# A change to a kernel

A Trainium2 kernel in Tile. Each change is traced through the code before it is run; then its result is given, and at the end why.

## The inputs

From the reference program:

~~~python
D_MODEL = 2048
BATCH = 1
SEQ = 512
DEPTH = 1
CHUNK = 64
HEAD_DIM = 128
N_MIXERS = 4
HEADS_PER_MIXER = D_MODEL // (N_MIXERS * HEAD_DIM)
D_GROUP = HEADS_PER_MIXER * HEAD_DIM
D_MIX = N_MIXERS * D_GROUP
DN_CONV = 4
B_PREV_CHUNKS = 8
REL_CLIP = 256
SWA_WINDOW = 128
C_PREV_CHUNKS = SWA_WINDOW // CHUNK
C_KV_HEADS = HEADS_PER_MIXER // 2
SGU_BLOCK = 128
D_FF = ((8 * D_MODEL // 3 + 127) // 128) * 128
FFN_CONV = 3
EPS = 1e-6
IN_SPLITS = ((D_GROUP,) * 4 + (HEADS_PER_MIXER,) * 2 + (D_GROUP,) * 3
             + (D_GROUP, C_KV_HEADS * HEAD_DIM, C_KV_HEADS * HEAD_DIM) + (D_GROUP, D_GROUP))
N_IN = sum(IN_SPLITS)
kernel_name = 'hybrid_parallel_group_streaming_encoder'
_first_inputs = setup_inputs
_narrow_inputs = setup_inputs
~~~

The reference program's inputs, by name, type and shape:

~~~text
x: float32 [1, 512, 2048]
c: float32 [1, 2048]
ada_w: float32 [1, 2048, 12288]
ada_b: float32 [1, 12288]
mix_pre_g: float32 [1, 2048]
mix_post_g: float32 [1, 2048]
w_in: float32 [1, 2048, 5640]
dn_conv_w: float32 [1, 4, 1536]
dn_a_log: float32 [1, 4]
dn_dt_bias: float32 [1, 4]
dn_norm_g: float32 [1, 128]
rel_bias: float32 [1, 4, 513]
sinks: float32 [1, 4]
sgu_norm_g: float32 [1, 512]
sgu_w: float32 [1, 4, 128, 128]
sgu_b: float32 [1, 4, 128]
w_out: float32 [1, 2048, 2048]
ffn_pre_g: float32 [1, 2048]
ffn_post_g: float32 [1, 2048]
ffn_w_up: float32 [1, 2048, 11008]
ffn_conv_w: float32 [1, 3, 5504]
ffn_conv_b: float32 [1, 5504]
ffn_w_down: float32 [1, 5504, 2048]
~~~

## The kernel

This version passes the check below. Parts that the changes do not touch are left out, as marked.

~~~python
import math
from contextlib import ExitStack
import numpy as np
import concourse.bass as bass
import concourse.tile as tile
from concourse import mybir
from concourse._compat import with_exitstack
F32 = mybir.dt.float32
F32R = mybir.dt.float32r
AF = mybir.ActivationFunctionType
ALU = mybir.AluOpType
AX = mybir.AxisListType
P = 128
T = 512
NTT = T // P
D = 2048
KT = D // P
H = 4
HD = 128
FF = 5504
NFT = FF // P
UW = 1024
EPS = 1e-6
NEG = -1e30
QK = HD ** -0.5
AQ, AK, AV, AG, AB, AA = 0, 512, 1024, 1536, 2048, 2052
BQ, BK, BV, CQ, CK, CV, DU, DV = 2056, 2568, 3080, 3592, 4104, 4360, 4616, 5128
CVW = 264
SHM, SCM, GTM, SHF, SCF, GTF = (i * D for i in range(6))
NG, NP, NB = 5, 4, 10
PLAIN = list(range(2 * NG * NP, NFT))
KSTEPS = [(0, 1), (2, 3), (4, 5), (6, 7), (8, 9, 10, 11), (12, 13, 14, 15)]
def cols(a, n):
    return list(range(a, a + n))
def plan_in():
    out = []
    for s, ks in enumerate(KSTEPS):
        for key, base in (("k", AK), ("q", AQ), ("v", AV), ("g", AG)):
# ... lines 39 to 47 left out
    allk = tuple(range(KT))
    def fm(key, base, n):
        for j in range(0, n, 2):
            us = [(allk[i:i + 4], cols(base + j * P, 256)) for i in range(0, KT, 4)]
            out.append(("FM", [(key, j), (key, j + 1)], allk, None, us))
    def tm(key, base):
        us = [(allk[i:i + 2], cols(base, 512)) for i in range(0, KT, 2)]
        out.append(("TM", key, allk, None, us))
# ... lines 56 to 63 left out
def plan_out():
    order = list(range(8)) + list(range(12, 16)) + list(range(8, 12))
    return [[(tuple(order[i:i + 2]), cols(cb * 512, 512)) for i in range(0, KT, 2)] for cb in range(4)]
def cross(k, c0, c1):
    return [((k,), c0 + c1), ((k + 1,), c1 + c0)]
def plan_up():
    plain = {}
    for pr in (PLAIN[:2], PLAIN[2:]):
        w = len(pr) * P
        nk = UW // w
        plain[pr[0]] = [
            [(tuple(range(i, i + nk)), cols(half * FF + pr[0] * P, w)) for i in range(0, KT, nk)]
            for half in range(2)
        ]
    fast = []
    for p in range(2):
        for n in range(NB):
            for j in range(NP):
                fast += cross(2 * (p * NP + j), cols(n * 512, 512), cols(FF + n * 512, 512))
    return plain, fast
def plan_down():
    fast = []
    for g in range(NG):
        for np_ in range(2):
            c0, c1 = cols(np_ * 1024, 512), cols(np_ * 1024 + 512, 512)
            for j in range(NP):
                fast += cross(2 * (g * NP + j), c0, c1)
    plain = [(tuple(PLAIN[:2]), cols(cb * 512, 512)) for cb in range(4)]
    plain += [(tuple(PLAIN[2:]), cols(h * 1024, 1024)) for h in range(2)]
    return fast, plain
def plan_ada():
    first = [cols(SCM + c * 256, 256) + cols(SHM + c * 256, 256) for c in range(8)]
    gtm = [cols(GTM + c * 512, 512) for c in range(4)]
    ff = [cols(SCF + c * 256, 256) + cols(SHF + c * 256, 256) for c in range(8)]
    gtf = [cols(GTF + c * 512, 512) for c in range(4)]
    return first + gtm + ff + gtf
class Packer:
    def __init__(self):
        self.units = []
    def add(self, unit):
        self.units.append(unit)
        return len(self.units) - 1
    def pack(self, w):
        out = np.zeros((len(self.units), P, UW), w.dtype)
        wv = w.reshape(w.shape[0] // P, P, w.shape[1])
        for i, (ks, cs) in enumerate(self.units):
            c0 = np.asarray(cs)
            blk = wv[list(ks)][:, :, c0]
            out[i, :, :len(ks) * len(cs)] = blk.transpose(1, 0, 2).reshape(P, -1)
        return out
def all_plans():
    pin, pout, pup, pdn, pada = Packer(), Packer(), Packer(), Packer(), Packer()
    gin = [(k, key, ks, s, [(pin.add(u), u) for u in us]) for k, key, ks, s, us in plan_in()]
    gout = [[(pout.add(u), u) for u in us] for us in plan_out()]
    plain, fast = plan_up()
    gup = {f: [[(pup.add(u), u) for u in us] for us in halves] for f, halves in plain.items()}, [pup.add(u) for u in fast]
    fast, plain = plan_down()
    gdn = [(pdn.add(u), u) for u in plain], [pdn.add(u) for u in fast]
    gada = [[(pada.add(((2 * i, 2 * i + 1), cs))) for i in range(8)] for cs in plan_ada()]
    return (pin, gin), (pout, gout), (pup, gup), (pdn, gdn), (pada, gada)
CST = [("ident", P), ("blk", P), ("top", P), ("bot", P), ("triB", P), ("tril", P), ("tri", 64), ("neg", 64), ("strict", 64), ("offd", 64)]
CSTO, _at = {}, 0
# ... lines 126 to 128 left out
NCST = _at
COLP = [("bsc", 16), ("bsh", 16), ("preg", 16), ("bscf", 16), ("bshf", 16), ("fpreg", 16), ("cond", 16),
# ... lines 131 to 135 left out
NCOL = _at
# ... lines 137 to 154 left out
    cst = np.concatenate([d[k] for k, _ in CST], axis=1)
# ... lines 156 to 166 left out
    (pin, _), (pout, _), (pup, _), (pdn, _), (pada, _) = all_plans()
    def col(v):
        v = np.asarray(v).reshape(-1, P)
        return v.T
    ab = i["ada_b"][0]
    cw = i["dn_conv_w"][0]
    fw = i["ffn_conv_w"][0]
# ... lines 174 to 187 left out
    cst, ali, x0 = host_consts()
# ... lines 189 to 200 left out
def trunk_kernel(ctx: ExitStack, tc: tile.TileContext, a: dict, out: bass.AP):
    nc = tc.nc
    (_, gin), (_, gout), (_, gup), (_, gdn), (_, gada) = all_plans()
    def pool(name, bufs, **kw):
        return tc.tile_pool(name=name, bufs=bufs, **kw)
    cp = ctx.enter_context(pool("cp", 1))
    hold = ExitStack()
    hp = hold.enter_context(pool("hp", 1, side="right"))
    wp = ctx.enter_context(pool("wp", NHL))
    sp = ctx.enter_context(pool("sp", 12))
    pp = ctx.enter_context(pool("pp", 4, space=bass.MemoryType.PSUM))
    dp = ctx.enter_context(pool("dp", 1, space=bass.MemoryType.DRAM))
    mixing = ExitStack()
    gp = mixing.enter_context(pool("gp", 1))
    tp = mixing.enter_context(pool("tp", NT_))
    scope = [ExitStack()]
    cur = [scope[0].enter_context(pool("ma", NM))]
    def new_scope(name, n):
        scope[0].close()
        scope[0] = ExitStack()
        cur[0] = scope[0].enter_context(pool(name, n))
    uid = [0]
    def nm(s):
        uid[0] += 1
        return f"{s}{uid[0]}"
    def mt(s="m", shape=(P, 512), dt=F32):
        return cur[0].tile(list(shape), dt, tag="m", name=nm(s))
    def tt_(s="t"):
        return tp.tile([P, 512], F32, tag="t", name=nm(s))
    def st(n, s="s"):
        return sp.tile([P, n], F32, tag=f"s{n}", name=nm(s))
    def acc(s="acc"):
        return pp.tile([P, 512], F32, tag="acc", name=nm(s))
    def mx(s="mx"):
        return pp.tile([P, 512], F32, tag="mx", name=nm(s))
    V, S, G, TE = nc.vector, nc.scalar, nc.gpsimd, nc.tensor
    cst = cp.tile([P, NCST], F32, name="cst")
    cs = {n: cst[:, o:o + w] for n, (o, w) in CSTO.items()}
    ident = cs["ident"]
    colp = cp.tile([P, NCOL], F32, name="colp")
    nc.sync.dma_start(out=colp, in_=a["colp"])
    def cv(n):
        o, w = COLO[n]
        return colp[:, o:o + w]
    ones = cp.tile([P, P], F32, name="ones")
    G.memset(ones, 1.0)
    epst = cp.tile([P, 1], F32, name="epst")
    G.memset(epst, EPS)
    def bc3(ap, n):
        return ap.unsqueeze(2).broadcast_to([ap.shape[0], ap.shape[1], n])
    def rep(ap, n):
        return ap.unsqueeze(1).broadcast_to([ap.shape[0], n, ap.shape[1]])
    def v4(ap):
        return ap.rearrange("p (a b) -> p a b", a=4)
    def v2(ap):
        return ap.rearrange("p (a b) -> p a b", a=2)
    def v8(ap):
        return ap.rearrange("p (a b) -> p a b", a=8)
    def rstd(ss, n, s="r"):
        w = ss.shape[1]
        sd = st(w, s + "d")
        S.activation(sd, ss, AF.Sqrt, bias=epst, scale=1.0 / n)
        r = st(w, s)
        V.reciprocal(r, sd)
        return r, sd
    def wunit(src, nk, w, own=True):
        raw = wraw() if own else araw()
        nc.sync.dma_start(out=raw[:, :nk * w], in_=src[:, :nk * w])
        step = max(1, 512 // w)
        out_ = []
        for j in range(0, nk, step):
            m = min(step, nk - j) * w
            hi = wp.tile([P, 512], F32R, tag="hi", name=nm("hi"))
            lo = wp.tile([P, 512], F32R, tag="lo", name=nm("lo"))
            split(raw[:, j * w:j * w + m], hi[:, :m], lo[:, :m])
            out_ += [(hi[:, i * w:(i + 1) * w], lo[:, i * w:(i + 1) * w]) for i in range(min(step, nk - j))]
        return out_
    def wraw():
        return wp.tile([P, UW], F32, tag="raw", name=nm("raw"), bufs=NRAW)
    def araw():
        return gp.tile([P, UW], F32, tag="ada", name=nm("ada"), bufs=NADA)
    def split(src, hi, lo):
        S.activation(hi, src, AF.Copy)
        V.tensor_tensor(lo, src, hi, ALU.subtract)
    def mm3(o, sh, sl, mh, ml, first, last):
        TE.matmul(o, sh, mh, start=first, stop=False)
        TE.matmul(o, sh, ml, start=False, stop=False)
        TE.matmul(o, sl, mh, start=False, stop=last)
    def hslot(kt, s):
        return (hp.tile([P, 512], F32R, tag=f"hh{kt}", name=nm(s + "h")),
                hp.tile([P, 512], F32R, tag=f"hl{kt}", name=nm(s + "l")))
    cond = cp.tile([P, 16], F32, name="cond")
    tc0 = st(16)
    S.activation(tc0, cv("cond"), AF.Tanh, scale=0.5)
    V.scalar_tensor_tensor(cond, tc0, 1.0, cv("cond"), ALU.add, ALU.mult)
    V.tensor_scalar(cond, cond, 0.5, None, ALU.mult)
    bsc1 = cp.tile([P, 16], F32, name="bsc1")
    V.tensor_scalar(bsc1, cv("bsc"), 1.0, None, ALU.add)
    bscf1 = cp.tile([P, 16], F32, name="bscf1")
    V.tensor_scalar(bscf1, cv("bscf"), 1.0, None, ALU.add)
    mixing_open = [True]
    def galloc(s, dt=F32):
        if mixing_open[0]:
            return gp.tile([P, 512], dt, tag="ga", name=nm(s), bufs=NGA)
        return mt(s, dt=dt)
    def gemv_unit(accs, eng, uidx, i, wide=True):
        if wide:
            raw = araw()
            nc.sync.dma_start(out=raw, in_=a["ada"][uidx])
        for j in range(2):
            c1 = cond[:, 2 * i + j:2 * i + j + 1]
            if wide:
                src = raw[:, j * 512:(j + 1) * 512]
            else:
                src = mt("ada")
                nc.sync.dma_start(out=src, in_=a["ada"][uidx][:, j * 512:(j + 1) * 512])
            if eng not in accs:
                accs[eng] = galloc("ga")
                if eng is V:
                    V.tensor_scalar(accs[eng], src, c1, None, ALU.mult)
                else:
                    S.activation(accs[eng], src, AF.Copy, scale=c1)
            elif eng is V:
                V.scalar_tensor_tensor(accs[eng], src, c1, accs[eng], ALU.mult, ALU.add)
            else:
                S.activation(src, src, AF.Copy, scale=c1)
                G.tensor_tensor(accs[eng], accs[eng], src, ALU.add)
    def join(accs):
        ts = list(accs.values())
        if len(ts) == 2:
            V.tensor_tensor(ts[0], ts[0], ts[1], ALU.add)
        return ts[0]
    def mod_cols(ga, bs1, bsh, g, c):
        ps = mx("gps")
        for j in range(4):
            TE.matmul(ps[:, j:j + 1], ga[:, j * P:(j + 1) * P], ones[:, 0:1], start=True, stop=True)
        ca = cp.tile([P, 2], F32, name=nm("ca"))
        cb = cp.tile([P, 2], F32, name=nm("cb"))
        sl = slice(2 * c, 2 * c + 2)
        V.tensor_tensor(ca, ps[:, 0:2], bs1[:, sl], ALU.add)
        V.tensor_tensor(ca, ca, g[:, sl], ALU.mult)
        V.tensor_tensor(cb, ps[:, 2:4], bsh[:, sl], ALU.add)
        return ca, cb
    xT = []
    for kt in range(KT):
        xT.append(hp.tile([P, 512], F32, tag=f"hl{kt}", name=nm("x")))
        nc.sync.dma_start(out=xT[kt], in_=a["xT"][kt])
    def x_norm():
        ps = mx("xss")
        for kt in range(KT):
            sq = tt_("sq")
            S.activation(sq, xT[kt], AF.Square)
            TE.matmul(ps, ones, sq, start=kt == 0, stop=kt == KT - 1)
        rB = gp.tile([P, 512], F32, name="rB")
        S.activation(rB, ps, AF.Sqrt, bias=epst, scale=1.0 / D)
        V.reciprocal(rB, rB)
        return rB
    rB = x_norm()
    hh, hl = [None] * KT, [None] * KT
    def make_h(kt, ca, cb):
        h_ = gp.tile([P, 512], F32, tag="xn", name=nm("xn"), bufs=NBR)
        G.tensor_tensor(h_, xT[kt], rB, ALU.mult)
        hh[kt] = hp.tile([P, 512], F32R, tag=f"hh{kt}", name=nm("hh"))
        S.activation(hh[kt], h_, AF.Identity, bias=cb, scale=ca)
        S.activation(h_, h_, AF.Identity, bias=cb, scale=ca)
        hl[kt] = hp.tile([P, 512], F32R, tag=f"hl{kt}", name=nm("hl"))
        G.tensor_tensor(hl[kt], h_, hh[kt], ALU.subtract)
    def mod_units(c):
        accs = {}
        for i in range(8):
            yield lambda i=i: gemv_unit(accs, (G, V, G, V, G, V, G, V)[i], gada[c][i], i, c > 0)
        def fin():
            ca, cb = mod_cols(join(accs), bsc1, cv("bsh"), cv("preg"), c)
            for j in range(2):
                make_h(2 * c + j, ca[:, j:j + 1], cb[:, j:j + 1])
        yield fin
    pace = [0, 0.0]
    def between():
        pace[1] += pace[0]
        while pace[1] >= 1:
            pace[1] -= 1
            bg_step()
    def fm_group(g, evict, ws=None):
        _, keys, ks, step, us = g
        n = len(keys)
        if len(us) == 1:
            (ui, (uk, uc)) = us[0]
            if ws is None:
                ws = wunit(a["w_in"][ui], len(uk), len(uc))
            for t in range(n):
                p_ = acc()
                o = slice(t * P, (t + 1) * P)
                for j, kt in enumerate(uk):
                    mm3(p_, ws[j][0][:, o], ws[j][1][:, o], hh[kt], hl[kt], j == 0, j == len(uk) - 1)
                evict(keys[t], p_, step)
            return
        ps = None
        for n_, (ui, (uk, uc)) in enumerate(us):
            ws = wunit(a["w_in"][ui], len(uk), len(uc), n_ % 2 == 0)
            between()
            if ps is None:
                ps = [acc() for t in range(n)]
            for j, kt in enumerate(uk):
                for t in range(n):
                    o = slice(t * P, (t + 1) * P)
                    mm3(ps[t], ws[j][0][:, o], ws[j][1][:, o], hh[kt], hl[kt], kt == ks[0], kt == ks[-1])
        for t in range(n):
            evict(keys[t], ps[t], step)
    def tm_mm(p_, sh, sl, wh, wl, first, last):
        TE.matmul(p_, sh, wh, start=first, stop=False)
        TE.matmul(p_, sh, wl, start=False, stop=False)
        TE.matmul(p_, sl, wh, start=False, stop=last)
    def tm_group(g, evict):
        _, key, ks, step, us = g
        ps = None
        for n_, (ui, (uk, uc)) in enumerate(us):
            w = len(uc)
            ws = wunit(a["w_in"][ui], len(uk), w, n_ % 2 == 0)
            between()
            if ps is None:
                ps = [acc() for _ in range(NTT)]
            order = [(j, tt) for j in range(len(uk)) for tt in range(NTT)]
            if len(us) == 1:
                order = [(j, tt) for tt in range(NTT) for j in range(len(uk))]
            for j, tt in order:
                kt = uk[j]
                sl = slice(tt * P, (tt + 1) * P)
                tm_mm(ps[tt][:, :w], hh[kt][:, sl], hl[kt][:, sl], ws[j][0], ws[j][1], kt == ks[0], kt == ks[-1])
        for tt in range(NTT):
            evict(key, tt, ps[tt], step)
    std = dp.tile([30, P, 512], F32, name="std")
    STG = {"g": 0, "bv": 4, "bk": 8, "dv": 12, "ck": 16, "bq": 18, "cq": 22, "du": 26}
    cvb = gp.tile([P, 4, CVW], F32, name="cvb")
    part = {}
    def ev_early_fm(key, ps, step):
        if step == 0:
            part[key] = mt("pa")
            S.activation(part[key], ps, AF.Copy)
        else:
            V.tensor_tensor(part[key], part[key], ps, ALU.add)
        if key[0] == "g" and step == len(KSTEPS) - 1:
            t = tt_("sg")
            x_ = part.pop(key)
            S.activation(t, x_, AF.Tanh, scale=0.5)
            V.scalar_tensor_tensor(t, t, 1.0, x_, ALU.add, ALU.mult)
            nc.sync.dma_start(out=std[STG["g"] + key[1]], in_=t)
    def ev_early_tm(key, tt, ps, step):
        if step == 0:
            S.activation(cvb[:, tt, :], ps[:, :CVW], AF.Copy)
        else:
            V.tensor_tensor(cvb[:, tt, :], cvb[:, tt, :], ps[:, :CVW], ALU.add)
    early = [g for g in gin if g[3] is not None]
    late = [g for g in gin if g[3] is None]
    first = list(mod_units(0))
    for f in first[:6]:
        f()
    ui, (uk, uc) = early[0][4][0]
    w0 = wunit(a["w_in"][ui], len(uk), len(uc))
    for f in first[6:]:
        f()
    nextc = 1
    for s, ks in enumerate(KSTEPS):
        gs = [g for g in early if g[3] == s]
        fs = []
        upto = (KSTEPS[s + 1][-1] + 1) // 2 if s + 1 < len(KSTEPS) else 8
        while nextc < upto:
            fs += list(mod_units(nextc))
            nextc += 1
        for i, g in enumerate(gs):
            if g[0] == "FM":
                fm_group(g, ev_early_fm, w0 if s == i == 0 else None)
            else:
                tm_group(g, ev_early_tm)
            n = -(-len(fs) // max(1, len(gs) - 2 - i))
            for f in fs[:n]:
                f()
            fs = fs[n:]
    nc.sync.dma_start(out=cst, in_=a["cst"])
    mixd = dp.tile([KT, P, 512], F32, name="mixd")
    sfd = dp.tile([2, D], F32, name="sfd")
    fcol = []
    ones_r = cp.tile([P, P], F32R, name="ones_r")
    S.activation(ones_r, ones, AF.Copy)
    accd = dp.tile([16, P, 512], F32, name="accd")
    def bg_units(cs_):
        for c in cs_:
            accs = {}
            for i in range(8):
                yield lambda c=c, i=i, accs=accs: gemv_unit(accs, (G, V)[i % 2] if c < 20 else V, gada[c][i], i, c < 20)
            yield lambda c=c, accs=accs: nc.sync.dma_start(out=accd[c - 8], in_=join(accs))
    def rtile(s, dt=F32):
        if mixing_open[0]:
            return gp.tile([P, 512], dt, tag="xn", name=nm(s), bufs=NBR)
        return mt(s, dt=dt)
    def bg_row(c):
        ga, gh, gl = rtile("ga"), rtile("gh", F32R), rtile("gl", F32R)
        nc.sync.dma_start(out=ga, in_=accd[c - 8])
        split(ga, gh, gl)
        ps = mx("gtps")
        TE.matmul(ps, ones_r, gh, start=True, stop=False)
        TE.matmul(ps, ones_r, gl, start=False, stop=True)
        return ps
    def gate_row(c, w, o):
        ps = bg_row(c)
        gt, pg = rtile("gt"), rtile("pg")
        sl = slice(o * 512, (o + 1) * 512)
        nc.sync.dma_start(out=gt, in_=a["gtb"][:, w * D + o * 512:w * D + (o + 1) * 512].partition_broadcast(P))
        nc.sync.dma_start(out=pg, in_=a["mpg" if w == 0 else "fpg"][0:1, sl].partition_broadcast(P))
        V.tensor_tensor(gt, gt, ps, ALU.add)
        V.tensor_tensor(gt, gt, pg, ALU.mult)
        return gt
    def ff_row(c):
        ps = bg_row(c)
        row = rtile("row")[0:1, :]
        V.tensor_copy(row, ps[0:1, :])
        o = slice((c - 12) * 256, (c - 11) * 256)
        nc.sync.dma_start(out=sfd[:, o].rearrange("a (o b) -> o a b", o=1), in_=row.rearrange("p (a b) -> p a b", a=2))
    def ff_cols():
        for w, bs in ((0, bscf1), (1, cv("bshf"))):
            f = cp.tile([P, 16], F32, name=nm("fcol"))
            nc.sync.dma_start(out=f, in_=sfd[w:w + 1, :].rearrange("o (k p) -> p (o k)", p=P))
            V.tensor_tensor(f, f, bs, ALU.add)
            if w == 0:
                V.tensor_tensor(f, f, cv("fpreg"), ALU.mult)
            fcol.append(f)
    bg = bg_units(range(8, 20))
    def bg_step(n=1):
        for _ in range(n):
            f = next(bg, None)
            if f is None:
                return
            f()
    tmt = {}
    def ev_late_fm(key, ps, step):
        n_, j = key
        t = tt_("lf")
        if n_ == "du":
            S.activation(t, ps, AF.Gelu_apprx_tanh)
            V.tensor_tensor(t, t, sgo[j], ALU.mult)
            put_mix(12 + j, t)
            return
        S.activation(t, ps, AF.Copy)
        nc.sync.dma_start(out=std[STG[n_] + j], in_=t)
    def ev_late_tm(key, tt, ps, step):
        t = tt_("lt")
        S.activation(t, ps, AF.Gelu_apprx_tanh if key == "dv" else AF.Copy)
        nc.sync.dma_start(out=std[STG[key] + tt], in_=t)
    def late_groups(name, rate):
        pace[0] = rate
        for g in late:
            if (g[1][0][0] if g[0] == "FM" else g[1]) == name:
                if g[0] == "FM":
                    fm_group(g, ev_late_fm)
                else:
                    tm_group(g, ev_late_tm)
    def staged(name, j):
        t = mt("sd")
        nc.sync.dma_start(out=t, in_=std[STG[name] + j])
        return t
    smallt = cp.tile([P, 12], F32, name="smallt")
    S.dma_start(out=smallt, in_=a["small"].partition_broadcast(P))
    def conv_silu2(key, ct):
        x_ = part.pop(key)
        y = mt("cv")
        w = cv("cw")
        V.tensor_scalar(y, x_, w[:, ct * 4 + 3:ct * 4 + 4], None, ALU.mult)
        for i in (2, 1, 0):
            d = 3 - i
            V.scalar_tensor_tensor(y[:, d:], x_[:, :T - d], w[:, ct * 4 + i:ct * 4 + i + 1], y[:, d:], ALU.mult, ALU.add)
        S.activation(x_, y, AF.Tanh, scale=0.5)
        V.scalar_tensor_tensor(y, x_, 1.0, y, ALU.add, ALU.mult)
        return y
    def s16(s):
        return cp.tile([P, 16], F32, name=nm(s))
    def ht(ap):
        return ap.rearrange("p (h t) -> p t h", h=4)
    beta, la, z, e_, pz, s2_ = s16("beta"), s16("la"), st(16, "z"), st(16, "e"), st(16, "pz"), st(16, "s2")
    S.activation(ht(beta), cvb[:, :, 256:260], AF.Tanh, scale=0.5)
    V.tensor_scalar(beta, beta, 0.5, 0.5, ALU.mult, ALU.add)
    V.tensor_tensor(ht(z), cvb[:, :, 260:264], rep(smallt[:, 4:8], 4), ALU.add)
    V.scalar_tensor_tensor(e_, z, -1.0, z, ALU.mult, ALU.max)
    S.activation(e_, e_, AF.Exp, scale=-1.0)
    V.tensor_scalar(pz, e_, 2.0, None, ALU.add)
    V.reciprocal(pz, pz)
    V.tensor_tensor(e_, e_, pz, ALU.mult)
    V.tensor_tensor(s2_, e_, e_, ALU.mult)
    V.tensor_scalar(pz, s2_, 1.0 / 17, 1.0 / 15, ALU.mult, ALU.add)
    for dn in (13, 11, 9, 7, 5, 3, 1):
        V.tensor_tensor(pz, pz, s2_, ALU.mult)
        V.tensor_scalar(pz, pz, 1.0 / dn, None, ALU.add)
    V.tensor_tensor(pz, pz, e_, ALU.mult)
    V.tensor_scalar(z, z, 0.0, None, ALU.max)
    V.scalar_tensor_tensor(la, pz, 2.0, z, ALU.mult, ALU.add)
    nea = st(4)
    S.activation(nea, smallt[:, 0:4], AF.Exp)
    V.tensor_scalar(nea, nea, -1.0, None, ALU.mult)
    V.tensor_tensor(v4(la), v4(la), bc3(nea, 4), ALU.mult)
    gps = mx("g")
    TE.matmul(gps[:, 0:16], cs["triB"], la, start=True, stop=True)
    TE.matmul(gps[:, 16:32], cs["blk"], la, start=True, stop=True)
    TE.matmul(gps[:, 32:48], cs["top"], la, start=True, stop=True)
    TE.matmul(gps[:, 48:64], cs["bot"], la, start=True, stop=True)
    ng_ = s16("ng")
    V.tensor_scalar(ng_, gps[:, 0:16], -1.0, None, ALU.mult)
    kd = s16("kd")
    V.tensor_tensor(kd, gps[:, 16:32], ng_, ALU.add)
    S.activation(kd, kd, AF.Exp)
    V.tensor_tensor(kd, kd, beta, ALU.mult)
    egl = cp.tile([P, 2, 16], F32, name="egl")
    S.activation(egl.rearrange("p a b -> p (a b)"), gps[:, 32:64], AF.Exp)
    kq = [[mt("kq").rearrange("p (m s c) -> p m s c", m=2, s=4) for _ in range(2)] for _ in range(H)]
    for key, base, c_, sl in (("k", 4, 0.5, slice(1, 3)), ("q", 0, 0.5 * QK, slice(0, 4, 3))):
        ebias = cp.tile([P, 1], F32, name=nm("ebias"))
        G.memset(ebias, EPS / (c_ * c_))
        for h in range(H):
            y = conv_silu2((key, h), base + h)
            sq = mt("sq")
            S.activation(sq, y, AF.Square)
            ssp = mx("ss")
            for tt in range(NTT):
                TE.matmul(ssp[:, tt:tt + 1], sq[:, tt * P:(tt + 1) * P], ones[:, 0:1], start=True, stop=True)
            nr = st(4, "nr")
            S.activation(nr, ssp[:, 0:4], AF.Sqrt, bias=ebias, scale=0.25 / (c_ * c_))
            V.reciprocal(nr, nr)
            G.tensor_tensor(v4(sq), rep(ident, 4), bc3(nr, P), ALU.mult)
            ps = mx("nB")
            TE.matmul(ps, ones, sq, start=True, stop=True)
            for m in range(2):
                i0 = y[:, m * 256:(m + 1) * 256].rearrange("p (m s c) -> p m s c", m=2, s=2)
                i1 = ps[:, m * 256:(m + 1) * 256].rearrange("p (m s c) -> p m s c", m=2, s=2)
                V.tensor_tensor(kq[h][m][:, :, sl, :], i0, i1, ALU.mult)
    def kqc(h, n, q):
        return kq[h][n // 4][:, (n // 2) % 2, ((1, 2), (0, 3))[q][n % 2], :]
    kpr = []
    for tt in range(NTT):
        ps = mx("kT")
# ... lines 637 to 644 left out
    for tt in range(NTT):
        ps = mx("vT")
        for h in range(H):
            TE.transpose(ps[:, h * P:(h + 1) * P], vT[h][:, tt * P:(tt + 1) * P], ident)
        t = mt("vt")
        S.activation(t, ps, AF.Copy, scale=0.5)
        vtm.append(t)
    attn, ktl = [], []
    kdc = mt("kdc").rearrange("p (g c) -> p g c", g=16)
    for hp_ in range(2):
        g8 = slice(8 * hp_, 8 * hp_ + 8)
        tl = mt("tl")
        V.tensor_tensor(v8(tl), rep(cs["tri"], 8), bc3(la[:, g8], 64), ALU.mult)
        gb = mx("gB")
        TE.matmul(gb, cs["blk"], tl, start=True, stop=True)
        dec = tl
        V.tensor_tensor(v8(dec), v8(gb), rep(cs["neg"], 8), ALU.add)
        V.tensor_tensor(v8(dec), v8(dec), bc3(ng_[:, g8], 64), ALU.add)
        S.activation(dec, dec, AF.Exp)
        V.tensor_tensor(v8(dec), v8(dec), bc3(beta[:, g8], 64), ALU.mult)
        prod = []
        for q in (1, 0):
            ps = mx("kk")
            for g in range(8):
                h, tt = 2 * hp_ + g // 4, g % 4
                for e in range(2):
                    TE.matmul(ps[64 * e:64 * e + 64, g * 64:(g + 1) * 64], kqc(h, 2 * tt + e, 0), kqc(h, 2 * tt + e, q),
                              start=True, stop=True)
            prod.append(ps)
        at = mt("at")
        V.tensor_tensor(at, prod[0], dec, ALU.mult)
        attn.append(at)
        V.tensor_tensor(v8(dec), v8(dec), rep(cs["strict"], 8), ALU.mult)
        kk = mt("kk")
        V.tensor_tensor(kk, prod[1], dec, ALU.mult)
        for b in range(4):
            r = slice(32 * b, 32 * b + 32)
            c = slice((b % 2) * 32, (b % 2) * 32 + 32)
            G.tensor_copy(kdc[r, g8, :], v8(kk)[r, :, c])
        V.tensor_tensor(v8(kk), v8(kk), rep(cs["offd"], 8), ALU.mult)
        ktl.append(kk)
    kdd = dp.tile([P, 16, 32], F32, name="kdd")
    S.dma_start(out=kdd, in_=kdc)
    for h in range(H):
        tl = mt("tg")
        V.tensor_tensor(v4(tl), rep(cs["triB"], 4), bc3(la[:, 4 * h:4 * h + 4], P), ALU.mult)
        gb = mx("gF")
        TE.matmul(gb, ones, tl, start=True, stop=True)
        S.activation(tl, gb, AF.Exp)
        for m in range(2):
            i1 = tl[:, m * 256:(m + 1) * 256].rearrange("p (m s c) -> p m s c", m=2, s=2)
            for sl in (slice(0, 4, 3), slice(1, 3)):
                V.tensor_tensor(kq[h][m][:, :, sl, :], kq[h][m][:, :, sl, :], i1, ALU.mult)
    kts = [mt("kts").rearrange("p (s c) -> p s c", s=16) for _ in range(2)]
    kv_ = kdd.rearrange("(b s) g c -> b g s c", b=4)
    for half in range(2):
        for b in range(4):
            p0 = half * 64 + b * 16
            for m in range(2):
                eng = S if half == 0 else nc.sync
                eng.dma_start(out=kts[m][p0:p0 + 16], in_=kv_[b, :, m * 16:(m + 1) * 16, :])
    x0t = mt("x0")
    nc.sync.dma_start(out=x0t, in_=a["x0"])
    xv = x0t.rearrange("p (i c) -> p i c", i=32)
    tmp = mt("tmpi").rearrange("p (i c) -> p i c", i=32)
    for j in range(31):
        n = 31 - j
        V.tensor_tensor(tmp[:, :n, :], bc3(kts[j // 16][:, j % 16, j + 1:32], 16),
                        xv[:, j:j + 1, :].broadcast_to([P, n, 16]), ALU.mult)
        V.tensor_tensor(xv[:, j + 1:, :], xv[:, j + 1:, :], tmp[:, :n, :], ALU.subtract)
    xtr = mt("xtr")
    xtv = xtr.rearrange("p (c i) -> p c i", c=16)
    V.tensor_copy(xtv, x0t.rearrange("p (i c) -> p c i", i=32))
    md = dp.tile([P, 16, 32], F32, name="md")
    mtd = dp.tile([P, 16, 32], F32, name="mtd")
    mdv = md.rearrange("(b i) g c -> b g i c", b=4)
    mtv = mtd.rearrange("(b c) g i -> b g c i", b=4)
    for half in range(2):
# ... lines 723 to 728 left out
    S.dma_start(out=mc.rearrange("p (g c) -> p g c", g=16), in_=md)
# ... lines 730 to 733 left out
        for src, dst in ((mc, mbd), (mtc, mtb)):
# ... lines 735 to 752 left out
    ngc = cp.tile([P, 1], F32, name="ngc")
# ... lines 754 to 757 left out
        tt, e = n // 2, n % 2
        ro = slice(64 * e, 64 * e + 64)
        ko = slice(64 - 64 * e, 128 - 64 * e)
        def gsl(h):
            o = ((h % 2) * 4 + tt) * 64
            return slice(o, o + 64)
# ... lines 764 to 816 left out
    def put_mix(kt, t):
        nc.sync.dma_start(out=mixd[kt], in_=t)
    def softmax_norm(p_, w, den):
        rs = st(1)
        V.reciprocal(rs, den)
        V.tensor_scalar(p_[:, :w], p_[:, :w], rs, None, ALU.mult)
# ... lines 823 to 829 left out
    mv = cp.tile([P, 4, 2], F32, name="mv")
    for tt in range(NTT):
# ... lines 832 to 836 left out
    vr, _ = rstd(mv[:, :, 1], 1, "vr")
    for tt in range(NTT):
# ... lines 839 to 841 left out
    for g in range(4):
        ps = mx("sg")
        for tt in range(NTT):
            TE.matmul(ps[:, tt * P:(tt + 1) * P], tmt[("dv", tt)][:, g * P:(g + 1) * P], sgw[:, g * P:(g + 1) * P],
                      start=True, stop=True)
        t = cur[0].tile([P, 512], F32, tag="sgo", name=nm("sgo"), bufs=4)
# ... lines 848 to 850 left out
    for tt in range(NTT):
# ... lines 852 to 878 left out
        ps = mx("pv")
# ... lines 880 to 929 left out
        ps = mx("cv")
# ... lines 931 to 941 left out
    korder = [kt for _, (uk, _) in gout[0] for kt in uk]
    def load_mix(uk):
        raw = wraw()
        nc.sync.dma_start(out=raw.rearrange("p (k t) -> p k t", k=2), in_=mixd[uk[0]:uk[0] + 2].rearrange("k p t -> p k t"))
        for j, kt in enumerate(uk):
            mh[kt], ml[kt] = hslot(kt, "m")
            split(raw[:, j * 512:(j + 1) * 512], mh[kt], ml[kt])
    sy = cp.tile([P, 4, 16], F32, name="sy")
    ygd = dp.tile([NTT, 4, P, 512], F32, name="ygd")
    ygT = []
    def turn(ygs):
        for j in range(4):
            ps = mx("hT")
            for tt in range(NTT):
                TE.transpose(ps[:, tt * P:(tt + 1) * P], ygs[tt][:, j * P:(j + 1) * P], ident)
            t = mt("ygT")
            S.activation(t, ps, AF.Copy)
            ygT.append(t)
    def x_sums(cb):
        xs = []
        for tt in range(NTT):
            if tt % 2 == 0:
                xw = araw()
            xr = xw[:, tt % 2 * 512:(tt % 2 + 1) * 512]
            nc.sync.dma_start(out=xr, in_=a["x"][tt * P:(tt + 1) * P, cb * 512:(cb + 1) * 512])
            jk = galloc("jx")
            S.activation(jk, xr, AF.Square, accum_out=sy[:, 3, tt * 4 + cb:tt * 4 + cb + 1])
            xs.append(xr)
        return xs
    prev = None
    gts = [gate_row(8, 0, 0)]
    for cb in range(4):
        gt = gts.pop(0)
        ps = None
        us = gout[cb]
        ws = {}
        for n_, (ui, (uk, uc)) in enumerate(us):
# ... lines 979 to 999 left out
        for tt in range(NTT):
# ... lines 1001 to 1017 left out
    s3 = cp.tile([P, 16], F32, name="s3")
    V.reduce_sum(s3, sy.rearrange("p a (b c) -> p (a b) c", b=4), AX.X)
    r1 = cp.tile([P, 4], F32, name="r1")
# ... lines 1021 to 1026 left out
    r2, _ = rstd(s1, D, "r2")
    r12 = cp.tile([P, 4], F32, name="r12")
    def to_h2(kt, src, t):
        sc_, bi = fcol[0][:, kt:kt + 1], fcol[1][:, kt:kt + 1]
        hh[kt], hl[kt] = hslot(kt, "f")
        S.activation(hh[kt], src, AF.Identity, bias=bi, scale=sc_)
        S.activation(t, src, AF.Identity, bias=bi, scale=sc_)
        V.tensor_tensor(hl[kt], t, hh[kt], ALU.subtract)
        if kt % 2:
            p, j = divmod(kt // 2, NP)
            put_blocks(xw[0], h2d[p, :, :, j, :])
    h2d = dp.tile([2, 8, P, NP, 256], F32, name="h2d")
    actd = dp.tile([NG, 8, P, NP, 256], F32, name="actd")
    def put_blocks(q, dst):
        nc.sync.dma_start(out=dst[0:4].rearrange("i p c -> p i c"), in_=v4(q))
    def put_sums(q, s_, dst, eng):
        q, s_ = v4(q), v4(s_)
        eng.tensor_tensor(s_[:, 3, :], q[:, 1, :], q[:, 3, :], ALU.add)
        eng.tensor_tensor(s_[:, 1, :], q[:, 0, :], q[:, 1, :], ALU.subtract)
        eng.tensor_tensor(s_[:, 0, :], s_[:, 3, :], q[:, 0, :], ALU.subtract)
        eng.tensor_tensor(s_[:, 2, :], q[:, 2, :], s_[:, 0, :], ALU.subtract)
        return lambda: nc.sync.dma_start(out=dst[4:8].rearrange("i p c -> p i c"), in_=s_)
    rB2, xw = [], [None]
    def diag(r_, eng):
        dg = mt("dg")
        eng.tensor_tensor(v4(dg), rep(ident, 4), bc3(r_, P), ALU.mult)
        return dg
    def make_row(dg):
        ps = mx("rB")
        TE.matmul(ps, ones, dg, start=True, stop=True)
        t = mt("rB")
        S.activation(t, ps, AF.Copy)
        rB2.append(t)
# ... lines 1060 to 1062 left out
    for tt in range(NTT):
# ... lines 1064 to 1078 left out
        ps = mx("hT")
        j = kt - 12
        for tt in range(NTT):
# ... lines 1082 to 1091 left out
    pld = dp.tile([len(PLAIN), P, 512], F32, name="pld")
    def switch():
        scope[0].close()
        mixing.close()
        mixing_open[0] = False
        ap_[0] = ctx.enter_context(pool("ap", 1))
        scope[0] = ExitStack()
        cur[0] = scope[0].enter_context(pool("mf", NF))
    def glu(f, pa, pg, y):
        cw, cb_ = cv("fcw"), cv("fcb")
        t = mt("fa")
        S.activation(t, pa, AF.Copy, scale=cw[:, 3 * f + 2:3 * f + 3])
        V.scalar_tensor_tensor(t[:, 1:], pa[:, :T - 1], cw[:, 3 * f + 1:3 * f + 2], t[:, 1:], ALU.mult, ALU.add)
        V.scalar_tensor_tensor(t[:, 2:], pa[:, :T - 2], cw[:, 3 * f:3 * f + 1], t[:, 2:], ALU.mult, ALU.add)
        S.activation(t, t, AF.Gelu_apprx_tanh, bias=cb_[:, f:f + 1])
        V.tensor_tensor(y, t, pg, ALU.mult)
    def up_plain(pr, first=False):
        n = len(pr)
        w = n * P
        ps = [None, None]
# ... lines 1112 to 1133 left out
    STEPS = (("X", True, 0, "B11", 0, 0), ("Z", True, 2, "B21", 0, 0), ("X", False, 4, "T2", 0, 1),
# ... lines 1135 to 1138 left out
    def a_tile(src, i, load=True):
        h_, l_ = (ap_[0].tile([P, 1024], F32R, tag=f"{x}{i}", name=nm("a" + x)) for x in "hl")
        if load:
            if dn[0] is None:
                raw = cur[0].tile([P, 1024], F32, tag="ar", name=nm("ar"), bufs=4)
            else:
                raw = dn[0].tile([P, 1024], F32, tag="ar", name=nm("ar"), bufs=2)
            nc.sync.dma_start(out=raw, in_=src[STEPS[i][2]].rearrange("p j c -> p (j c)"))
            S.activation(h_, raw, AF.Copy)
            (V, G)[i % 2].tensor_tensor(l_, raw, h_, ALU.subtract)
        return h_, l_
    def draw():
        n = nraw[0] % (NRAW + NRAW1 + NRAW2)
        nraw[0] += 1
        if NRAW1 <= n < NRAW + NRAW1:
            return wraw()
        if n < NRAW1:
            return ap_[0].tile([P, UW], F32, tag="raw1", name=nm("raw"), bufs=NRAW1)
        return dn[0].tile([P, UW], F32, tag="raw2", name=nm("raw"), bufs=NRAW2)
    def t2(dt=F32):
        return dn[0].tile([P, 512], dt, tag="t2", name=nm("t2"), bufs=NP + 1)
    def dsplit(src, eng):
        if nsp[0] < 2 * NP or nsp[0] % (NHL + NHL2) < NHL:
            h_, l_ = (wp.tile([P, 512], F32R, tag=x, name=nm(x)) for x in ("hi", "lo"))
        else:
            h_, l_ = (dn[0].tile([P, 512], F32R, tag=x, name=nm(x), bufs=NHL2) for x in ("hi", "lo"))
        nsp[0] += 1
        S.activation(h_, src, AF.Copy)
        eng.tensor_tensor(l_, src, h_, ALU.subtract)
        return h_, l_
    def fast_block(A, src, units, bank, evict, after, slow=()):
        b = []
        for j in range(NP):
# ... lines 1172 to 1178 left out
        for i, (ch, fresh, _, key, half, co) in enumerate(STEPS):
# ... lines 1180 to 1205 left out
    def add_to(c, tt, co, ps, new):
        if c[tt][co] is None:
            c[tt][co] = new()
            S.activation(c[tt][co], ps, AF.Copy)
        else:
            V.tensor_tensor(c[tt][co], c[tt][co], ps, ALU.add)
    LAST = {(0, 0): 1, (1, 1): 4, (0, 1): 5, (1, 0): 6}
    up_plain(PLAIN[:2], True)
    def late_sums(p, j, new):
        q = new()
        nc.sync.dma_start(out=v4(q), in_=h2d[p, 0:4, :, j, :].rearrange("i p c -> p i c"))
        return lambda eng: put_sums(q, q, h2d[p, :, :, j, :], eng)
    def qtile():
        return cur[0].tile([P, 1024], F32, tag="q", name=nm("q"), bufs=NQ)
    for j in range(NP):
        late_sums(0, j, lambda: ap_[0].tile([P, 1024], F32, tag="raw1", name=nm("q"), bufs=NRAW1))(V)()
    up_plain(PLAIN[2:])
    A = [a_tile(h2d[0], i) for i in range(NA0)]
# ... lines 1224 to 1229 left out
    partd = dp.tile([NB, NTT, 2, P, 512], F32, name="partd")
    x1d = dp.tile([NTT, 2, P, 1024], F32, name="x1d")
    gtd = dp.tile([4, 512], F32, name="gtd")
    bg = bg_units(range(20, 24))
    def ctile():
        return cpl.tile([P, 512], F32, tag="c", name=nm("c"))
# ... lines 1236 to 1251 left out
            def after(i, p=p, n=n, c=c):
                if not p:
                    for (half, co), k in LAST.items():
                        if k == i:
                            for tt in (2 * half, 2 * half + 1):
                                nc.sync.dma_start(out=partd[n, tt, co], in_=c[tt][co])
                if not p and not n and NA0 + i < 7:
                    A.append(a_tile(h2d[0], NA0 + i))
                if n == NB - 1:
                    A[i] = a_tile((h2d[1], actd[0])[p], i)
# ... lines 1262 to 1293 left out
    def ytile():
        ny[0] += 1
        return ctile() if ny[0] <= NC else ds.tile([P, 512], F32, tag="y", name=nm("y"), bufs=16 - NC)
    for g in range(NG):
        for np_ in range(2):
            def after(i, g=g, np_=np_):
                if np_ == 1 and g + 1 < NG:
                    A[i] = a_tile(actd[g + 1], i)
# ... lines 1302 to 1304 left out
    wide = [a_tile(None, i, False) for i in range(7)]
# ... lines 1306 to 1313 left out
    for ui, (uk, uc) in gdn[0]:
        raw = wraw()
        nc.sync.dma_start(out=raw, in_=a["w_dn"][ui])
        for j in range(2):
            f, cb = (uk[j], uc[0] // 512) if len(uk) == 2 else (uk[0], uc[0] // 512 + j)
            ws[(f, cb)] = slots[len(ws)]
            split(raw[:, j * 512:(j + 1) * 512], *ws[(f, cb)])
    gts = []
    for c in (0, 2):
        t = draw()
        nc.sync.dma_start(out=t, in_=gtd[c:c + 2, :].rearrange("c n -> (c n)").partition_broadcast(P))
        gts.append(t)
    for tt in range(NTT):
        sl = slice(tt * P, (tt + 1) * P)
        sq = st(4)
        x1 = []
        for h in range(2):
            t = draw()
            nc.sync.dma_start(out=t, in_=x1d[tt, h])
            x1.append(t)
        for cb in range(4):
            ps = mx("dl")
# ... lines 1336 to 1340 left out
            V.tensor_tensor(y, y, ps, ALU.add)
            S.activation(t2(), y, AF.Square, accum_out=sq[:, cb:cb + 1])
            G.tensor_tensor(y, y, gts[cb // 2][:, cb % 2 * 512:(cb % 2 + 1) * 512], ALU.mult)
        ss = st(1)
        V.reduce_sum(ss, sq, AX.X)
        r, _ = rstd(ss, D, "rf")
        for cb in range(4):
            y = ya[tt][cb]
            V.scalar_tensor_tensor(y, y, r, x1[cb // 2][:, cb % 2 * 512:(cb % 2 + 1) * 512], ALU.mult, ALU.add)
            nc.sync.dma_start(out=out[sl, cb * 512:(cb + 1) * 512], in_=y)
NM = 25
NMB = 21
NT_ = 4
NF = 6
NRAW = 4
NHL = 4
NRAW1 = 4
NRAW2 = 4
NC = 10
NQ = 3
NU = 4
SLOW = ()
NHL2 = 4
NADA = 5
RATE = (.5, .5, 1, 2, 3, 3, 3)
NGA = 4
NBR = 4
NA0 = 3
def kernel(**inputs):
    import concourse.bacc as bacc
    from concourse.bass_utils import run_bass_kernel_spmd
    arrays = host_pack(inputs)
    nc = bacc.Bacc("TRN2", target_bir_lowering=False, num_devices=1)
    aps = {}
    for n, v in arrays.items():
        aps[n] = nc.dram_tensor(n, v.shape, mybir.dt.from_np(v.dtype), kind="ExternalInput").ap()
    o = nc.dram_tensor("out", (T, D), F32, kind="ExternalOutput").ap()
    with tile.TileContext(nc) as tc:
        trunk_kernel(tc, aps, o)
    r = run_bass_kernel_spmd(nc, [arrays], core_ids=[0])
    return r.results[0]["out"].reshape(1, T, D)
~~~

## The check

Each version is built for the chip and then run in the instruction-level simulator with its race detector on. The run must end, and the outputs must be finite and agree with the reference within bounds. A version can fail by a data race, a semaphore race, a deadlock, NaN or inf, wrong values, a read of memory that it has not written, or a refusal by the build. The simulator fills memory that was never written with NaN and refuses most reads of bytes that still belong to an earlier tile. Tile gives a tile its slot at its first write; tiles of one tag take their slots in the order in which the code first writes them, while other ready work may be reordered; a deadlock over slots is found when the kernel is built.

## Change 1, to the kernel above

~~~diff
--- before.py
+++ after.py
@@ -93,6 +93,7 @@
     return fast, plain
 def plan_ada():
     first = [cols(SCM + c * 256, 256) + cols(SHM + c * 256, 256) for c in range(8)]
+    first[0] = [i for kt in range(2) for base in (SCM, SHM) for i in cols(base + kt * P, P)]
     gtm = [cols(GTM + c * 512, 512) for c in range(4)]
     ff = [cols(SCF + c * 256, 256) + cols(SHF + c * 256, 256) for c in range(8)]
     gtf = [cols(GTF + c * 512, 512) for c in range(4)]
@@ -279,9 +280,9 @@
         return wp.tile([P, UW], F32, tag="raw", name=nm("raw"), bufs=NRAW)
     def araw():
         return gp.tile([P, UW], F32, tag="ada", name=nm("ada"), bufs=NADA)
-    def split(src, hi, lo):
+    def split(src, hi, lo, eng=None):
         S.activation(hi, src, AF.Copy)
-        V.tensor_tensor(lo, src, hi, ALU.subtract)
+        (eng or V).tensor_tensor(lo, src, hi, ALU.subtract)
     def mm3(o, sh, sl, mh, ml, first, last):
         TE.matmul(o, sh, mh, start=first, stop=False)
         TE.matmul(o, sh, ml, start=False, stop=False)
@@ -289,6 +290,11 @@
     def hslot(kt, s):
         return (hp.tile([P, 512], F32R, tag=f"hh{kt}", name=nm(s + "h")),
                 hp.tile([P, 512], F32R, tag=f"hl{kt}", name=nm(s + "l")))
+    smallt = cp.tile([P, 12], F32, name="smallt")
+    S.dma_start(out=smallt, in_=a["small"].partition_broadcast(P))
+    nea = cp.tile([P, 4], F32, name="nea")
+    S.activation(nea, smallt[:, 0:4], AF.Exp)
+    V.tensor_scalar(nea, nea, -1.0, None, ALU.mult)
     cond = cp.tile([P, 16], F32, name="cond")
     tc0 = st(16)
     S.activation(tc0, cv("cond"), AF.Tanh, scale=0.5)
@@ -303,19 +309,23 @@
         if mixing_open[0]:
             return gp.tile([P, 512], dt, tag="ga", name=nm(s), bufs=NGA)
         return mt(s, dt=dt)
-    def gemv_unit(accs, eng, uidx, i, wide=True):
+    def gemv_unit(accs, eng, uidx, i, wide=True, half=None):
+        w = 512 if half is None else 256
         if wide:
             raw = araw()
             nc.sync.dma_start(out=raw, in_=a["ada"][uidx])
+        elif half is not None:
+            raw = mt("ada")
+            nc.sync.dma_start(out=v2(raw), in_=v2(a["ada"][uidx])[:, :, half * 256:(half + 1) * 256])
         for j in range(2):
             c1 = cond[:, 2 * i + j:2 * i + j + 1]
-            if wide:
-                src = raw[:, j * 512:(j + 1) * 512]
+            if wide or half is not None:
+                src = raw[:, j * w:(j + 1) * w]
             else:
                 src = mt("ada")
                 nc.sync.dma_start(out=src, in_=a["ada"][uidx][:, j * 512:(j + 1) * 512])
             if eng not in accs:
-                accs[eng] = galloc("ga")
+                accs[eng] = galloc("ga")[:, :w]
                 if eng is V:
                     V.tensor_scalar(accs[eng], src, c1, None, ALU.mult)
                 else:
@@ -346,29 +356,59 @@
         xT.append(hp.tile([P, 512], F32, tag=f"hl{kt}", name=nm("x")))
         nc.sync.dma_start(out=xT[kt], in_=a["xT"][kt])
     def x_norm():
+        ss = gp.tile([P, 512], F32, name="rB")
+        s2 = galloc("ss")
+        warm = st(1)
+        S.activation(warm, tc0[:, 0:1], AF.Square)
+        S.activation(warm, warm, AF.Sqrt)
+        for kt in range(KT):
+            a_ = (ss, s2)[kt % 2]
+            sq = tt_("sq") if kt > 1 else a_
+            S.activation(sq, xT[kt], AF.Square)
+            if kt > 1:
+                V.tensor_tensor(a_, a_, sq, ALU.add)
+        V.tensor_tensor(ss, ss, s2, ALU.add)
         ps = mx("xss")
-        for kt in range(KT):
-            sq = tt_("sq")
-            S.activation(sq, xT[kt], AF.Square)
-            TE.matmul(ps, ones, sq, start=kt == 0, stop=kt == KT - 1)
-        rB = gp.tile([P, 512], F32, name="rB")
-        S.activation(rB, ps, AF.Sqrt, bias=epst, scale=1.0 / D)
-        V.reciprocal(rB, rB)
-        return rB
+        for tt in range(NTT):
+            TE.matmul(ps[:, tt:tt + 1], ss[:, tt * P:(tt + 1) * P], ones[:, 0:1], start=True, stop=True)
+        r, _ = rstd(ps[:, 0:NTT], D, "rx")
+        V.tensor_tensor(v4(ss), rep(ident, 4), bc3(r, P), ALU.mult)
+        ps = mx("xrB")
+        TE.matmul(ps, ones, ss, start=True, stop=True)
+        S.activation(ss, ps, AF.Copy)
+        return ss
     rB = x_norm()
     hh, hl = [None] * KT, [None] * KT
-    def make_h(kt, ca, cb):
-        h_ = gp.tile([P, 512], F32, tag="xn", name=nm("xn"), bufs=NBR)
-        G.tensor_tensor(h_, xT[kt], rB, ALU.mult)
+    def make_h(kt, ca, cb, h_=None):
+        if h_ is None:
+            h_ = xn(kt)
         hh[kt] = hp.tile([P, 512], F32R, tag=f"hh{kt}", name=nm("hh"))
         S.activation(hh[kt], h_, AF.Identity, bias=cb, scale=ca)
         S.activation(h_, h_, AF.Identity, bias=cb, scale=ca)
         hl[kt] = hp.tile([P, 512], F32R, tag=f"hl{kt}", name=nm("hl"))
-        G.tensor_tensor(hl[kt], h_, hh[kt], ALU.subtract)
+        (G if kt else V).tensor_tensor(hl[kt], h_, hh[kt], ALU.subtract)
+    def xn(kt):
+        h_ = gp.tile([P, 512], F32, tag="xn", name=nm("xn"), bufs=NBR)
+        (G if kt else V).tensor_tensor(h_, xT[kt], rB, ALU.mult)
+        return h_
+    def first_half(kt):
+        accs = {}
+        for i in range(8):
+            gemv_unit(accs, (G if i in HV else V), gada[0][i], i, False, kt)
+        h_ = xn(kt)
+        ga = join(accs)
+        ps = mx("gps")
+        for j in range(2):
+            TE.matmul(ps[:, j:j + 1], ga[:, j * P:(j + 1) * P], ones[:, 0:1], start=True, stop=True)
+        ca, cb = (cp.tile([P, 1], F32, name=nm("ca")) for _ in range(2))
+        sl = slice(kt, kt + 1)
+        V.scalar_tensor_tensor(ca, ps[:, 0:1], bsc1[:, sl], cv("preg")[:, sl], ALU.add, ALU.mult)
+        V.tensor_tensor(cb, ps[:, 1:2], cv("bsh")[:, sl], ALU.add)
+        make_h(kt, ca, cb, h_)
     def mod_units(c):
         accs = {}
         for i in range(8):
-            yield lambda i=i: gemv_unit(accs, (G, V, G, V, G, V, G, V)[i], gada[c][i], i, c > 0)
+            yield lambda i=i: gemv_unit(accs, (G, V, G, V, G, V, G, V)[i], gada[c][i], i)
         def fin():
             ca, cb = mod_cols(join(accs), bsc1, cv("bsh"), cv("preg"), c)
             for j in range(2):
@@ -451,13 +491,37 @@
             V.tensor_tensor(cvb[:, tt, :], cvb[:, tt, :], ps[:, :CVW], ALU.add)
     early = [g for g in gin if g[3] is not None]
     late = [g for g in gin if g[3] is None]
-    first = list(mod_units(0))
-    for f in first[:6]:
-        f()
-    ui, (uk, uc) = early[0][4][0]
-    w0 = wunit(a["w_in"][ui], len(uk), len(uc))
-    for f in first[6:]:
-        f()
+    g0, g1 = early[:2]
+    first_half(0)
+    tiles, fw = [], []
+    for g in (g0, g1):
+        fw.append(wraw())
+    fws = [[None] * 2 for _ in range(2)]
+    WE = (V, V)
+    def first_w(i, j):
+        ui = (g0, g1)[i][4][0][0]
+        o = slice(j * 512, (j + 1) * 512)
+        nc.sync.dma_start(out=fw[i][:, o], in_=a["w_in"][ui][:, o])
+        fws[i][j] = tuple(wp.tile([P, 512], F32R, tag=x, name=nm(x)) for x in ("hi", "lo"))
+        split(fw[i][:, o], *fws[i][j], WE[j])
+    for i in range(2):
+        first_w(i, 0)
+    tiles = [(0, t, acc()) for t in range(4)] + [(1, t, mx("acc")) for t in range(3)]
+    def first_mm(i, t, ps, js):
+        o = slice(t * P, (t + 1) * P)
+        for j in js:
+            mm3(ps, fws[i][j][0][:, o], fws[i][j][1][:, o], hh[j], hl[j], j == 0, j == 1)
+    for i, t, ps in tiles:
+        first_mm(i, t, ps, (0,))
+    first_half(1)
+    for i in range(2):
+        first_w(i, 1)
+    for i, t, ps in tiles:
+        first_mm(i, t, ps, (1,))
+        ev_early_fm((g0, g1)[i][1][t], ps, 0)
+    ps = acc()
+    first_mm(1, 3, ps, (0, 1))
+    ev_early_fm(g1[1][3], ps, 0)
     nextc = 1
     for s, ks in enumerate(KSTEPS):
         gs = [g for g in early if g[3] == s]
@@ -467,11 +531,13 @@
             fs += list(mod_units(nextc))
             nextc += 1
         for i, g in enumerate(gs):
-            if g[0] == "FM":
-                fm_group(g, ev_early_fm, w0 if s == i == 0 else None)
+            if s == 0 and i < 2:
+                pass
+            elif g[0] == "FM":
+                fm_group(g, ev_early_fm)
             else:
                 tm_group(g, ev_early_tm)
-            n = -(-len(fs) // max(1, len(gs) - 2 - i))
+            n = -(-len(fs) // max(1, len(gs) - 2 - i)) if s else FS0[i]
             for f in fs[:n]:
                 f()
             fs = fs[n:]
@@ -557,8 +623,6 @@
         t = mt("sd")
         nc.sync.dma_start(out=t, in_=std[STG[name] + j])
         return t
-    smallt = cp.tile([P, 12], F32, name="smallt")
-    S.dma_start(out=smallt, in_=a["small"].partition_broadcast(P))
     def conv_silu2(key, ct):
         x_ = part.pop(key)
         y = mt("cv")
@@ -591,9 +655,6 @@
     V.tensor_tensor(pz, pz, e_, ALU.mult)
     V.tensor_scalar(z, z, 0.0, None, ALU.max)
     V.scalar_tensor_tensor(la, pz, 2.0, z, ALU.mult, ALU.add)
-    nea = st(4)
-    S.activation(nea, smallt[:, 0:4], AF.Exp)
-    V.tensor_scalar(nea, nea, -1.0, None, ALU.mult)
     V.tensor_tensor(v4(la), v4(la), bc3(nea, 4), ALU.mult)
     gps = mx("g")
     TE.matmul(gps[:, 0:16], cs["triB"], la, start=True, stop=True)
@@ -680,7 +741,7 @@
         for b in range(4):
             r = slice(32 * b, 32 * b + 32)
             c = slice((b % 2) * 32, (b % 2) * 32 + 32)
-            G.tensor_copy(kdc[r, g8, :], v8(kk)[r, :, c])
+            V.tensor_copy(kdc[r, g8, :], v8(kk)[r, :, c])
         V.tensor_tensor(v8(kk), v8(kk), rep(cs["offd"], 8), ALU.mult)
         ktl.append(kk)
     kdd = dp.tile([P, 16, 32], F32, name="kdd")
@@ -1348,23 +1409,25 @@
             y = ya[tt][cb]
             V.scalar_tensor_tensor(y, y, r, x1[cb // 2][:, cb % 2 * 512:(cb % 2 + 1) * 512], ALU.mult, ALU.add)
             nc.sync.dma_start(out=out[sl, cb * 512:(cb + 1) * 512], in_=y)
-NM = 25
-NMB = 21
-NT_ = 4
-NF = 6
+NM = 24
+NMB = 20
+NT_ = 3
+NF = 4
 NRAW = 4
-NHL = 4
+NHL = 5
 NRAW1 = 4
 NRAW2 = 4
 NC = 10
 NQ = 3
 NU = 4
 SLOW = ()
-NHL2 = 4
+NHL2 = 3
 NADA = 5
-RATE = (.5, .5, 1, 2, 3, 3, 3)
-NGA = 4
-NBR = 4
+RATE = (1, 1, 2, 2, 3, 3, 3)
+NGA = 3
+NBR = 5
+HV = (1, 4)
+FS0 = (0, 3, 3, 3, 3)
 NA0 = 3
 def kernel(**inputs):
     import concourse.bacc as bacc
~~~

### Trace

1. Hunks in order.
- `plan_ada`: `first[0]` is reordered per kt as SCM then SHM, 128 columns each.
- `split` takes an `eng`.
- `smallt` and `nea` move to the front; `nea` becomes a `cp` tile.
- `gemv_unit` gains `half`, with a 256-wide path through `mt("ada")`, and `galloc("ga")[:, :w]`.
- `x_norm` is rewritten: `ss`, `s2`, `warm`, two PSUM tiles of tag `mx`, and `ident`.
- `make_h`, `xn`, `first_half` are new or altered; `mod_units` drops its narrow path.
- The first two groups are emitted by hand with `fws`, `tiles`, `first_mm`, `first_w`.
- The early loop skips two groups and paces step 0 by `FS0`.
- The old `smallt` and `nea` lines go.
- The `kdc` copies move from G to V.
- Constants: NM 24, NMB 20, NT_ 3, NF 4, NHL 5, NHL2 3, NGA 3, NBR 5, HV, FS0, RATE.

2. `plan_ada` against its reader. Unit columns are now SC(kt0), SH(kt0), SC(kt1), SH(kt1). `v2(a["ada"][uidx])[:, :, half*256:(half+1)*256]` takes 256 columns from each of the two K-rows, so `raw[:, j*256:(j+1)*256]` holds SC then SH for K-row j. In `first_half`, `ps[:, 0:1]` sums columns 0 to 127 (scale) and `ps[:, 1:2]` columns 128 to 255 (shift). These match `bsc1` and `bsh`. Only chunk 0 is reordered, and `first_half` is its only reader: `nextc = 1` starts `mod_units` at chunk 1. The layout agrees.

3. `gemv_unit` with `half`. Unit i=0 goes to V (HV is 1, 4), so V's first branch makes the accumulator; i=1 goes to G, whose first use is `S.activation(..., AF.Copy, scale=c1)`. `raw` is written in full, 2×256 columns, by its DMA. `join` adds two 256-wide views. `cond` is written before. No fault here.

4. `smallt` and `nea`. Their writers, the `S.dma_start` and the `Exp`, now stand first; the later readers `smallt[:, 4:8]` and `bc3(nea, 4)` find the same names. `nea` has its own slot in `cp`, so rotation of the small tiles cannot take it. Closed by the moved lines.

5. `x_norm`, accumulation. For kt 0 and 1, `sq` is `a_` itself, so `ss` and `s2` are first written by the Square activations; kt 2 to 15 add into them on V. `warm` is written from `tc0[:, 0:1]`, already written by the Tanh, and is a square before its Sqrt. `V.tensor_tensor(ss, ss, s2, ALU.add)` completes the sum. Four matmuls against `ones[:, 0:1]` write columns 0 to 3 of one bank; nothing is accumulated across them, so a cleared bit loses no data. `rstd(ps[:, 0:NTT], D, "rx")` reads written columns only.

6. `x_norm`, broadcast: `V.tensor_tensor(v4(ss), rep(ident, 4), bc3(r, P), ALU.mult)`. Who writes `ident` before this? It is `cs["ident"]`, a view of `cst`, and `cst = cp.tile([P, NCST], F32, name="cst")` only declares the tile. Among the first lines of the kernel only `colp` is loaded: `nc.sync.dma_start(out=colp, in_=a["colp"])`. The one line that writes `cst` is `nc.sync.dma_start(out=cst, in_=a["cst"])`, which stands after the whole early loop over `KSTEPS`. No hunk moves it: the early-loop hunk ends at `fs = fs[n:]`, just before it. The kernel body has no omitted line between its start and that load.

7. Could reordering save it? Tile tracks dependences in the order of the code. A read traced before the write yields at most a write-after-read edge, which holds the load behind the read. The read has no producer to wait for. Before the change, `x_norm` used `ones`, which `G.memset(ones, 1.0)` writes early, and the first users of `ident` came after the load. The new read therefore meets bytes never written on every schedule. With NaN fill, if the read were let through, `ss` would become NaN, then `rB`, `h_` and all of `hh`, `hl`.

8. PSUM tags in the hand-written groups. `tiles` takes four `acc` slots and three `mx` slots of four each. `first_half(1)` takes the fourth `mx` for `gps`. The eighth product takes `acc()` only after `ev_early_fm` of the first tiles has freed a slot. No slot cycle appears.

9. `hi`/`lo` slots: `first_w` writes four pairs, with NHL 5. `first_mm` keeps the two pairs of group 1 until the last call `first_mm(1, 3, ps, (0, 1))`; no fifth pair is demanded before it. `fw` holds two of four `raw` slots. The eight `part` tiles and the few `ada` tiles fit in 24.

10. First matmuls: `first_mm(i, t, ps, (0,))` has start at j=0 and no stop; j=1 resumes in the same bank, with no other group there. Under the PSUM rules of the Trainium skill, a bank whose only opener is that first matmul keeps its partial sum. Order holds.

11. `hl0` slots: `make_h(0)` writes `hl[0]` over `xT[0]`'s slot after `xn(0)` has read it; the Squares read it earlier. The release orders this.

12. `FS0`: step 0 hands on one chunk, `upto` = 2, so 9 functions; after groups 1, 2 and 3, three each run. All run before step 1 if at least four groups exist; the lines of `plan_in` that settle this are partly left out, though the printed key list has k, q, v, g.

13. `kdc` copies on V: each stays in one 32-partition block on both sides, with one SBUF input. Legal.

14. Weighing. One fault is certain and early: `rep(ident, 4)` in `x_norm` reads `cst` before its only load. The read itself comes before any NaN in an output, so the expected failure is a read of memory never written. A builder that refuses a read of a tile without a slot would show the same cause at build time, but the printed lines do not show that.

Verdict before the run: it reads memory that it has not written, or goes out of bounds (chance of passing: 3 in 100).

### Result

The version read memory that it had not written, or went out of bounds.

~~~text
RuntimeError: Attempt to read data for sbuf tensor cst_81 (id: 6) accessed memory that's uninitialized
~~~

## Trying a fix

Steps 6 and 7 of the trace already found this fault. The message's `cst_81` is the tile `cst`, whose `ident` columns `x_norm` reads; a repair can put its only load ahead of that read, here after the `xT` loads.

~~~diff
--- before.py
+++ after.py
@@ -356,4 +356,5 @@
         xT.append(hp.tile([P, 512], F32, tag=f"hl{kt}", name=nm("x")))
         nc.sync.dma_start(out=xT[kt], in_=a["xT"][kt])
+    nc.sync.dma_start(out=cst, in_=a["cst"])
     def x_norm():
         ss = gp.tile([P, 512], F32, name="rB")
@@ -542,5 +543,4 @@
                 f()
             fs = fs[n:]
-    nc.sync.dma_start(out=cst, in_=a["cst"])
     mixd = dp.tile([KT, P, 512], F32, name="mixd")
     sfd = dp.tile([2, D], F32, name="sfd")
~~~

The load now stands before `rep(ident, 4)`, so Tile orders the read after it, and every later user of `cs` keeps a written source. `cst` lies in `cp` with a slot of its own, so no count or space total changes. The remaining risk is a second fault behind the first, in left-out lines that meet the smaller `NM`, `NF` and `NHL2` or the larger `NHL`; the printed slot counts fit. Chance of passing: 87 in 100.

The patched version passed the check.

The run confirms that the load ahead of `x_norm` cures the fault; the patched version was not run on a chip. The two hunks were tested only together. The multiply by `rep(ident, 4)` needs `ident` alone but now waits for the one transfer that fills the whole of `cst`. Nothing of the change is given up. Beside the `colp` load, which also stands before `x_norm`, it should serve as well (not run).

## Why change 1 failed

Most reads of a tile, this one of `cst` included, need a writer traced before them; the code order and the run's message bear this out. Before the change, `x_norm` used `ones`, and the first use of `ident` came after the late load, which therefore did no harm.

A chip would be harmed too (not run): the code would scale by whatever the SBUF held, and unless those bytes happened to hold the identity, `rB` and every `hh` and `hl` would be wrong.

The trace in hindsight. The trace's forecast was right, and by the true cause. Steps 6 and 7 decided it and hold: the first traced the alias to its load, the second ruled out a rescue by reordering. Recounted: 7 tiles plus the eighth product make 8; step 0 hands on one chunk, 9 functions, run as 0, 3, 3 and 3 by `FS0`; four `hi`/`lo` pairs stand against `NHL` 5.

Step 12 rests partly on the left-out lines of `plan_in`. The first result settles the doubt in step 14: the read was refused as uninitialized, and the message is no refusal of a tile without a slot. The patched version passed with the load moved and nothing else altered, so no second fault was hidden behind the first in this check.

To carry over. When a change makes an early routine use a constant tile, or a view of one, find what writes it, a DMA or a compute instruction, and check that this write stands before the first read in the code; an alias defined early proves nothing about the load.
